# Gated pooling and convolution block with an MLP, four sequence blocks

A Trainium2 kernel in Tile, and a series of changes to it. Each change is traced through the code, then its result is given.

The kernel walks the sequence in four blocks of 512 positions, with features on the 128 partitions and most activations held as [128, 512] tiles. Each `product` call takes weights and activations split into a high and a low `F32R` part and adds three partial products in one PSUM tile of the "mm" tag; ScalarE and VectorE evacuate it. The depthwise convolution is a generator, `conv_steps`, whose VectorE steps are fed in by `bg` between products, while the normalised activations alternate between the pools `p_a` and `p_b`. Tile orders producers and consumers and gives a tile its slot at its first write, so the pool sizes and the `after=` dependencies decide how far later work may run ahead.

## The reference

~~~python
import jax, jax.numpy as jnp
from jax import lax
import numpy as np
D_MODEL = 1024
BATCH = 1
SEQ = 2048
DEPTH = 1
CHUNK = 64
POOL_WIDTH = D_MODEL // 2
POOL_GROUPS = 4
POOL_GROUP_DIM = POOL_WIDTH // POOL_GROUPS
POOL_WINDOWS = (2, 4, 8, 16)
CONV_WIDTH = D_MODEL // 2
CONV_K = 31
D_FF = 4 * D_MODEL
IN_COLS = POOL_WIDTH + 2 * CONV_WIDTH + 2 * D_MODEL
EPS = 1e-6
kernel_name = "hybrid_pool_conformer_conv_gated_block"
def rmsnorm(x, g):
    xf = x.astype(jnp.float32)
    y = xf * lax.rsqrt(jnp.mean(xf * xf, axis=-1, keepdims=True) + EPS)
    return (y * g.astype(jnp.float32)).astype(x.dtype)
def layernorm(x, g, b):
    xf = x.astype(jnp.float32)
    mu = jnp.mean(xf, axis=-1, keepdims=True)
    var = jnp.mean(jnp.square(xf - mu), axis=-1, keepdims=True)
    y = (xf - mu) * lax.rsqrt(var + EPS)
    return (y * g.astype(jnp.float32) + b.astype(jnp.float32)).astype(x.dtype)
def trailing_mean_minus_self(u, window):
    uf = u.astype(jnp.float32)
    c = jnp.cumsum(uf, axis=1)
    c_prev = jnp.pad(c, ((0, 0), (window, 0), (0, 0)))[:, : u.shape[1], :]
    count = jnp.minimum(jnp.arange(1, u.shape[1] + 1, dtype=jnp.float32), float(window))
    mean = (c - c_prev) / count[None, :, None]
    return (mean - uf).astype(u.dtype)
def pool_mixer(u, pool_w, pool_scale, w_pool_out):
    groups = jnp.split(u, POOL_GROUPS, axis=-1)
    pooled = jnp.stack([trailing_mean_minus_self(g, w) for g, w in zip(groups, POOL_WINDOWS)], axis=2)
    mixed = jnp.einsum('bsgc,gcd->bsgd', pooled, pool_w)
    mixed = mixed.reshape(u.shape) * pool_scale
    return mixed @ w_pool_out
def conformer_conv(glu_in, conv_w, conv_b, ln_g, ln_b, w_conv_out):
    a, gate = jnp.split(glu_in, 2, axis=-1)
    v = a * jax.nn.sigmoid(gate)
    rhs = conv_w.astype(v.dtype)[:, None, :]
    v = lax.conv_general_dilated(v, rhs, window_strides=(1,), padding=[(CONV_K - 1, 0)],
                                 dimension_numbers=('NWC', 'WIO', 'NWC'),
                                 feature_group_count=CONV_WIDTH) + conv_b
    v = layernorm(v, ln_g, ln_b)
    v = jax.nn.silu(v)
    return v @ w_conv_out
def setup_inputs(seed: int = 0) -> dict:
    key = jax.random.key(seed)
    ks = jax.random.split(key, 20)
    L, D = DEPTH, D_MODEL
    nrm = lambda k, shape, fan_in: jax.random.normal(k, shape, jnp.float32) * (fan_in ** -0.5)
    gain = lambda k, shape: 1.0 + 0.05 * jax.random.normal(k, shape, jnp.float32)
    return {
        "x": jax.random.normal(ks[0], (BATCH, SEQ, D), jnp.float32),
        "norm_mix_pre": gain(ks[1], (L, D)),
        "w_in": nrm(ks[2], (L, D, IN_COLS), D),
        "pool_w": nrm(ks[3], (L, POOL_GROUPS, POOL_GROUP_DIM, POOL_GROUP_DIM), POOL_GROUP_DIM),
        "pool_scale": gain(ks[4], (L, POOL_WIDTH)),
        "w_pool_out": nrm(ks[5], (L, POOL_WIDTH, D), POOL_WIDTH),
        "conv_w": nrm(ks[6], (L, CONV_K, CONV_WIDTH), CONV_K),
        "conv_b": 0.02 * jax.random.normal(ks[7], (L, CONV_WIDTH), jnp.float32),
        "conv_ln_g": gain(ks[8], (L, CONV_WIDTH)),
        "conv_ln_b": 0.02 * jax.random.normal(ks[9], (L, CONV_WIDTH), jnp.float32),
        "w_conv_out": nrm(ks[10], (L, CONV_WIDTH, D), CONV_WIDTH),
        "w_o": nrm(ks[11], (L, D, D), D),
        "norm_mix_post": gain(ks[12], (L, D)),
        "norm_mlp_pre": gain(ks[13], (L, D)),
        "w_up": nrm(ks[14], (L, D, D_FF), D),
        "w_down": nrm(ks[15], (L, D_FF, D), D_FF),
        "norm_mlp_post": gain(ks[16], (L, D)),
    }
def reference(x, norm_mix_pre, w_in, pool_w, pool_scale, w_pool_out, conv_w, conv_b,
              conv_ln_g, conv_ln_b, w_conv_out, w_o, norm_mix_post, norm_mlp_pre,
              w_up, w_down, norm_mlp_post):
    for l in range(DEPTH):
        h = rmsnorm(x, norm_mix_pre[l])
        proj = h @ w_in[l]
        u_pool, u_glu, g_a, g_b = jnp.split(
            proj, [POOL_WIDTH, POOL_WIDTH + 2 * CONV_WIDTH, POOL_WIDTH + 2 * CONV_WIDTH + D_MODEL], axis=-1)
        branch_a = pool_mixer(u_pool, pool_w[l], pool_scale[l], w_pool_out[l])
        branch_b = conformer_conv(u_glu, conv_w[l], conv_b[l], conv_ln_g[l], conv_ln_b[l], w_conv_out[l])
        merged = jax.nn.sigmoid(g_a) * branch_a + jax.nn.sigmoid(g_b) * branch_b
        x = x + rmsnorm(merged @ w_o[l], norm_mix_post[l])
        h = rmsnorm(x, norm_mlp_pre[l])
        f = jnp.square(jax.nn.relu(h @ w_up[l])) @ w_down[l]
        x = x + rmsnorm(f, norm_mlp_post[l])
    return x
_drawn_inputs = setup_inputs
def setup_inputs(seed=0):
    import zlib
    import numpy as np
    out = dict(_drawn_inputs(seed))
    spreads = {}
    factors = {'conv_b': 3.583, 'conv_ln_b': 6.818}
    for name, (base, spread) in spreads.items():
        noise = np.random.default_rng([zlib.crc32(name.encode()), seed]).standard_normal(out[name].shape)
        drawn = base * np.exp(spread * noise) if base else spread * noise
        out[name] = __import__('jax').numpy.asarray(drawn.astype(out[name].dtype))
    for name, factor in factors.items():
        out[name] = (out[name] * factor).astype(out[name].dtype)
    return out
~~~

## The kernel

This version passes the check below.

~~~python
from contextlib import ExitStack
import concourse.bass as bass
import concourse.tile as tile
from concourse import mybir
from concourse._compat import with_exitstack
from concourse.masks import make_identity
F32 = mybir.dt.float32
F32R = mybir.dt.float32r
I32 = mybir.dt.int32
AF = mybir.ActivationFunctionType
ALU = mybir.AluOpType
NOSYNC = mybir.DependencyInfo(mybir.DependencyClass.NoSync, mybir.DependencyReason.SCHED_ONLY)
P = 128
D = 1024
SEQ = 2048
T = 512
NB = SEQ // T
DC = D // P
CW = 512
CC = CW // P
TAPS = 31
DFF = 4096
WINDOWS = (2, 4, 8, 16)
HALO = 16
EPS = 1e-6
AHEAD = 150
URGENT = 1000
MAGIC = float(0x5F3759DF)
C_PRE = 0
C_PSC = 8
C_CB = 12
C_LG = 16
C_LB = 20
C_POST = 24
C_MPRE = 32
C_MPOST = 40
C_CNT = 48
C_CW = C_CNT + 4 * HALO
NCONST = C_CW + CC * TAPS
def f32(ap):
    return ap.bitcast(F32)
@with_exitstack
def block_kernel(
    ctx: ExitStack,
    tc: tile.TileContext,
    xt: bass.AP,
    w_in: bass.AP,
    w_pool: bass.AP,
    w_po: bass.AP,
    w_co: bass.AP,
    w_o: bass.AP,
    w_up: bass.AP,
    w_down: bass.AP,
    params: bass.AP,
    out: bass.AP,
):
    nc = tc.nc
    def pool(name, bufs, **kw):
        return ctx.enter_context(tc.tile_pool(name=name, bufs=bufs, **kw))
    PS = dict(space=bass.MemoryType.PSUM)
    p_const = pool("const", 1)
    p_a = pool("pa", 16)
    p_b = pool("pb", 16)
    p_x = pool("px", 16)
    p_acc = pool("pacc", 8)
    p_yz = pool("pyz", 9)
    p_tr = pool("ptr", 5)
    p_sg = pool("psg", 3)
    p_u = pool("pu", 2)
    p_s = pool("psc", 2)
    p_ss = pool("pss", 2)
    p_r = pool("prr", 2)
    p_sm = pool("psm", 4)
    p_wr = pool("pwr", 2)
    p_wh = pool("pwh", 3)
    p_wl = pool("pwl", 3)
    ps_mm = pool("psmm", 5, **PS)
    ps_st = pool("psst", 1, **PS)
    ps_rb = pool("psrb", 2, **PS)
    seq = [0]
    def nm(s):
        seq[0] += 1
        return f"{s}_{seq[0]}"
    def mk(pl, tag, dt=F32, shape=(P, T)):
        return pl.tile(list(shape), dt, tag=tag, name=nm(tag))
    cst = p_const.tile([P, NCONST], F32, tag="cst", name="cst")
    nc.sync.dma_start(cst, params)
    ident = p_const.tile([P, P], F32, tag="ident", name="ident")
    make_identity(nc, ident)
    ones = p_const.tile([P, P], F32, tag="ones", name="ones")
    nc.gpsimd.memset(ones, 1.0)
    inv_d = p_const.tile([P, 1], F32, tag="invd", name="inv_d")
    nc.gpsimd.memset(inv_d, 1.0 / D)
    inv_c = p_const.tile([P, 1], F32, tag="invc", name="inv_c")
    nc.gpsimd.memset(inv_c, 1.0 / CW)
    mean_c = p_const.tile([P, P], F32, tag="meanc", name="mean_c")
    nc.gpsimd.memset(mean_c, 1.0 / CW)
    v = [p_const.tile([P, TAPS - 1 + T], F32, tag=f"v{c}", name=f"v{c}") for c in range(CC)]
    uh = [p_const.tile([P, HALO], F32, tag=f"uh{c}", name=f"uh{c}") for c in range(CC)]
    for c in range(CC):
        nc.gpsimd.memset(v[c][:, : TAPS - 1], 0.0)
        nc.gpsimd.memset(uh[c], 0.0)
    def col(i):
        return cst[:, i : i + 1]
    def load_w(src, n=D):
        with tc.high_priority(offset=AHEAD):
            raw = mk(p_wr, "wr", F32, (P, D))
            hi = mk(p_wh, "wh", F32R, (P, D))
            lo = mk(p_wl, "wl", F32R, (P, D))
            nc.sync.dma_start(raw[:, :n], src)
            nc.scalar.copy(hi[:, :n], raw[:, :n])
            nc.vector.tensor_tensor(lo[:, :n], raw[:, :n], f32(hi[:, :n]), op=ALU.subtract)
        return hi, lo
    def product(w, at, rhs, lab="mm", c0=0, c1=T):
        ps = ps_mm.tile([P, T], F32, tag="mm", name=nm(lab))
        n = len(rhs)
        order = [(0, k, p) for k in range(n - 1) for p in (0, 1)]
        order += [(1, k, 0) for k in range(n - 1)]
        order += [(0, n - 1, 0), (0, n - 1, 1), (1, n - 1, 0)]
        for i, (wp, k, xp) in enumerate(order):
            nc.tensor.matmul(
                ps[:, c0:c1],
                w[wp][:, (at + k) * P : (at + k + 1) * P],
                rhs[k][xp][:, c0:c1],
                start=(i == 0),
                stop=(i == len(order) - 1),
            )
        return ps[:, c0:c1]
    def split(src, pl, tag):
        hi = mk(pl, tag, F32R)
        lo = mk(pl, tag, F32R)
        nc.scalar.copy(hi, src)
        i = nc.vector.tensor_tensor(lo, src, f32(hi), op=ALU.subtract)
        return (hi, lo), i
    def add_square(ss, src, first):
        if first:
            nc.scalar.activation(ss, src, AF.Square)
        else:
            sq = mk(p_tr, "tr")
            nc.scalar.activation(sq, src, AF.Square)
            nc.vector.tensor_tensor(ss, ss, sq, op=ALU.add)
    def inv_rms(ss, inv_n):
        with tc.high_priority(offset=URGENT):
            return inv_rms_(ss, inv_n)
    def inv_rms_(ss, inv_n):
        G = T // P
        st = mk(ps_st, "st", F32, (P, G))
        for g in range(G):
            nc.tensor.matmul(
                st[:, g : g + 1], ss[:, g * P : (g + 1) * P], inv_n, start=True, stop=True
            )
        a = mk(p_sm, "sa", F32, (P, G))
        nc.vector.tensor_scalar(a, st, EPS, None, op0=ALU.add)
        h = mk(p_sm, "sh", I32, (P, G))
        nc.vector.tensor_scalar(h, a.bitcast(I32), 1, None, op0=ALU.logical_shift_right)
        y = mk(p_sm, "sy", I32, (P, G))
        nc.vector.tensor_scalar(y, h, -1.0, MAGIC, op0=ALU.mult, op1=ALU.add)
        y = f32(y)
        for _ in range(3):
            t = mk(p_sm, "s1", F32, (P, G))
            nc.vector.tensor_tensor(t, y, y, op=ALU.mult)
            t2 = mk(p_sm, "s2", F32, (P, G))
            nc.vector.scalar_tensor_tensor(t2, t, -0.5, a, op0=ALU.mult, op1=ALU.mult)
            y2 = mk(p_sm, "sy", F32, (P, G))
            nc.vector.scalar_tensor_tensor(y2, t2, 1.5, y, op0=ALU.add, op1=ALU.mult)
            y = y2
        dg = mk(p_tr, "tr")
        nc.vector.tensor_tensor(
            dg.rearrange("p (g q) -> p g q", g=G),
            ident.unsqueeze(1).to_broadcast([P, G, P]),
            y.unsqueeze(2).to_broadcast([P, G, P]),
            op=ALU.mult,
        )
        rb = mk(ps_rb, "rb")
        nc.tensor.matmul(rb, ones, dg, start=True, stop=True)
        return rb
    def load_x(b):
        x = []
        for c in range(DC):
            t = mk(p_x, "x")
            nc.sync.dma_start(t, xt[b, :, c * T : (c + 1) * T])
            x.append(t)
        return x
    def norm_in(x):
        ss = mk(p_ss, "ss")
        for c in range(DC):
            add_square(ss, x[c], c == 0)
        rb = inv_rms(ss, inv_d)
        r = mk(p_r, "r")
        nc.scalar.copy(r, rb)
        return r
    def normed(x, r, gain, pl, tag, after=None):
        h = []
        for c in range(DC):
            t = mk(p_tr, "tr")
            i = nc.vector.scalar_tensor_tensor(t, x[c], col(gain + c), r, op0=ALU.mult, op1=ALU.mult)
            if after is not None:
                tc.add_manual_dep(i.ins, after, NOSYNC, reason="slots")
            hc, _ = split(t, pl, tag)
            h.append(hc)
        return h
    def glu(h, first):
        for c in range(CC):
            if not first:
                nc.vector.tensor_copy(v[c][:, : TAPS - 1], v[c][:, T:])
            w = load_w(w_in[12 - CC + c])
            pg = product(w, 0, h, 'glug')
            sg = mk(p_sg, "sg")
            nc.scalar.activation(sg, pg, AF.Sigmoid)
            w = load_w(w_in[4 + c])
            pa = product(w, 0, h, 'glua')
            nc.vector.tensor_tensor(v[c][:, TAPS - 1 :], pa, sg, op=ALU.mult)
    def conv_steps(z):
        y = []
        for c in range(CC):
            acc = mk(p_yz, "yz")
            y.append(acc)
            for k in range(TAPS):
                wk = col(C_CW + c * TAPS + k)
                if k == 0:
                    nc.vector.tensor_scalar(
                        acc, v[c][:, :T], wk, col(C_CB + c), op0=ALU.mult, op1=ALU.add
                    )
                else:
                    nc.vector.scalar_tensor_tensor(
                        acc, v[c][:, k : k + T], wk, acc, op0=ALU.mult, op1=ALU.add
                    )
                yield
        sm = mk(p_ss, "ss")
        nc.vector.tensor_tensor(sm, y[0], y[1], op=ALU.add)
        for c in range(2, CC):
            nc.vector.tensor_tensor(sm, sm, y[c], op=ALU.add)
        mu = mk(ps_rb, "rb")
        nc.tensor.matmul(mu, mean_c, sm, start=True, stop=True)
        yield
        ss = mk(p_ss, "ss")
        for c in range(CC):
            nc.vector.tensor_tensor(y[c], y[c], mu, op=ALU.subtract)
            add_square(ss, y[c], c == 0)
            yield
        rb = inv_rms(ss, inv_c)
        yield
        for c in range(CC):
            nc.vector.tensor_tensor(y[c], y[c], rb, op=ALU.mult)
            sg = mk(p_tr, "tr")
            nc.scalar.activation(sg, y[c], AF.Sigmoid, scale=col(C_LG + c), bias=col(C_LB + c))
            ln = mk(p_tr, "tr")
            nc.scalar.activation(ln, y[c], AF.Identity, scale=col(C_LG + c), bias=col(C_LB + c))
            nc.vector.tensor_tensor(y[c], ln, sg, op=ALU.mult)
            zc, _ = split(y[c], p_yz, "yz")
            z.append(zc)
            yield
    def pooled(g, ps, first):
        w = WINDOWS[g]
        u = mk(p_u, "u", F32, (P, HALO + T))
        nc.vector.tensor_copy(u[:, :HALO], uh[g])
        nc.scalar.copy(u[:, HALO:], ps)
        nc.vector.tensor_copy(uh[g], u[:, T:])
        s, m = u, 1
        while m < w:
            lo = HALO - (w - 2 * m)
            s2 = mk(p_s, "s", F32, (P, HALO + T))
            nc.vector.tensor_tensor(
                s2[:, lo:], s[:, lo:], s[:, lo - m : HALO + T - m], op=ALU.add
            )
            s, m = s2, 2 * m
        if first:
            nc.vector.tensor_tensor(
                s[:, HALO : HALO + w],
                s[:, HALO : HALO + w],
                cst[:, C_CNT + g * HALO : C_CNT + g * HALO + w],
                op=ALU.mult,
            )
        t = mk(p_tr, "tr")
        nc.vector.scalar_tensor_tensor(
            t, s[:, HALO:], 1.0 / w, u[:, HALO:], op0=ALU.mult, op1=ALU.subtract
        )
        return t
    def mixer(b, h, z, pl, tag, bg):
        pw = load_w(w_pool, CW)
        pin = []
        for g in range(CC):
            ps = product(load_w(w_in[g]), 0, h, 'pool')
            t = pooled(g, ps, b == 0)
            pin.append(split(t, pl, tag)[0])
            bg(7)
        mixed = []
        ma = []
        def mix(g):
            ps = product(pw, g, [pin[g]], 'mix')
            hi, lo = mk(pl, tag, F32R), mk(pl, tag, F32R)
            nc.scalar.activation(hi, ps, AF.Copy, scale=col(C_PSC + g))
            nc.vector.scalar_tensor_tensor(
                lo, ps, col(C_PSC + g), f32(hi), op0=ALU.mult, op1=ALU.subtract
            )
            mixed.append((hi, lo))
        wpo = wco = None
        sgs = {}
        LAG = 2
        for m in range(DC + LAG):
            if m < DC:
                pg = product(load_w(w_in[12 + m]), 0, h, "ga")
                sg = mk(p_sg, "sg")
                nc.scalar.activation(sg, pg, AF.Sigmoid)
                sgs[m] = sg
            if m == LAG - 1:
                for g in range(CC):
                    mix(g)
            m -= LAG
            if m < 0:
                continue
            if m % 2 == 0:
                wpo = load_w(w_po[m // 2])
            pa = product(wpo, CC * (m % 2), mixed, "A")
            t = mk(p_acc, "acc")
            nc.vector.tensor_tensor(t, pa, sgs.pop(m), op=ALU.mult)
            ma.append(t)
            bg(14)
        bg(1000)
        merged = []
        last = None
        for m in range(DC):
            pg = product(load_w(w_in[20 + m]), 0, h, 'gb')
            sg = mk(p_tr, "tr")
            nc.scalar.activation(sg, pg, AF.Sigmoid)
            if m % 2 == 0:
                wco = load_w(w_co[m // 2])
            pb = product(wco, CC * (m % 2), z, 'B')
            nc.vector.tensor_tensor(sg, pb, sg, op=ALU.mult)
            nc.vector.tensor_tensor(sg, sg, ma[m], op=ALU.add)
            hl, last = split(sg, pl, tag)
            merged.append(hl)
        return merged, last.ins.name
    def out_proj(merged):
        o = []
        ss = mk(p_ss, "ss")
        for m in range(DC):
            ps = product(load_w(w_o[m]), 0, merged, 'wo')
            t = mk(p_acc, "acc")
            nc.scalar.copy(t, ps)
            add_square(ss, ps, m == 0)
            o.append(t)
        return o, ss
    def residual(x, o, ss, gain):
        rb = inv_rms(ss, inv_d)
        for m in range(DC):
            nc.vector.scalar_tensor_tensor(o[m], o[m], col(gain + m), rb, op0=ALU.mult, op1=ALU.mult)
            nc.vector.tensor_tensor(x[m], x[m], o[m], op=ALU.add)
            yield m
    def mlp(h2, pl, tag, bg, at_end):
        acc = []
        ss = None
        name = None
        for q in range(4):
            f = []
            for j in range(8):
                ps = product(load_w(w_up[8 * q + j]), 0, h2, 'up')
                t = mk(p_tr, "tr")
                nc.scalar.activation(t, ps, AF.Relu)
                nc.scalar.activation(t, t, AF.Square)
                hl, last = split(t, pl, tag)
                name = last.ins.name
                f.append(hl)
                bg(3)
            if q == 3:
                at_end(name)
                ss = mk(p_ss, "ss")
            for m in range(DC):
                ps = product(load_w(w_down[8 * q + m]), 0, f, 'down')
                if q == 0:
                    t = mk(p_acc, "acc")
                    acc.append(t)
                    nc.scalar.copy(t, ps)
                else:
                    nc.vector.tensor_tensor(acc[m], acc[m], ps, op=ALU.add)
                if q == 3:
                    add_square(ss, acc[m], m == 0)
                bg(3)
        return acc, ss
    A, B = (p_a, "a"), (p_b, "b")
    x = load_x(0)
    r = norm_in(x)
    h = normed(x, r, C_PRE, *A)
    glu(h, True)
    z = []
    conv = conv_steps(z)
    def bg(n):
        for _ in range(n):
            if next(conv, 0) == 0:
                break
    for b in range(NB):
        z_now = z
        merged, name = mixer(b, h, z_now, *B, bg)
        if b + 1 < NB:
            xn = load_x(b + 1)
            rn = norm_in(xn)
            hg = normed(xn, rn, C_PRE, *A, after=name)
        o, ss = out_proj(merged)
        if b + 1 < NB:
            glu(hg, False)
            z = []
            conv = conv_steps(z)
        ss2 = mk(p_ss, "ss")
        for m in residual(x, o, ss, C_POST):
            add_square(ss2, x[m], m == 0)
        h2 = normed(x, inv_rms(ss2, inv_d), C_MPRE, *B)
        nxt = []
        def at_end(name):
            if b + 1 < NB:
                nxt.extend(normed(xn, rn, C_PRE, *B, after=name))
        acc, ss = mlp(h2, *A, bg, at_end)
        bg(1000)
        for m in residual(x, acc, ss, C_MPOST):
            nc.sync.dma_start(out[b, :, m * T : (m + 1) * T], x[m])
        if b + 1 < NB:
            x, h = xn, nxt
        A, B = B, A
def kernel(**inputs):
    import numpy as np
    import concourse.bacc as bacc
    from concourse.bass_utils import run_bass_kernel_spmd
    g = {k: np.asarray(a)[0] for k, a in inputs.items()}
    def tiles(w):
        k, m = w.shape
        return w.reshape(k // P, P, m // P, P).transpose(2, 1, 0, 3)
    def pairs(w):
        return tiles(w).reshape(4, 2, P, 4, P).transpose(0, 2, 1, 3, 4)
    def cols(w):
        return w.reshape(-1, P).T
    counts = np.stack(
        [w / np.minimum(np.arange(1, HALO + 1, dtype=np.float32), w) for w in WINDOWS]
    ).astype(np.float32)
    params = np.concatenate(
        [
            cols(g["norm_mix_pre"]),
            cols(g["pool_scale"]),
            cols(g["conv_b"]),
            cols(g["conv_ln_g"]),
            cols(g["conv_ln_b"]),
            cols(g["norm_mix_post"]),
            cols(g["norm_mlp_pre"]),
            cols(g["norm_mlp_post"]),
            np.broadcast_to(counts.reshape(1, -1), (P, 4 * HALO)),
            g["conv_w"].reshape(TAPS, CC, P).transpose(2, 1, 0).reshape(P, CC * TAPS),
        ],
        axis=1,
    )
    arrays = {
        "xt": g["x"].reshape(NB, T, DC, P).transpose(0, 3, 2, 1).reshape(NB, P, DC * T),
        "w_in": tiles(g["w_in"]).reshape(28, P, D),
        "w_pool": g["pool_w"].transpose(1, 0, 2).reshape(P, CW),
        "w_po": pairs(g["w_pool_out"]).reshape(4, P, D),
        "w_co": pairs(g["w_conv_out"]).reshape(4, P, D),
        "w_o": tiles(g["w_o"]).reshape(8, P, D),
        "w_up": tiles(g["w_up"]).reshape(32, P, D),
        "w_down": np.stack([tiles(w) for w in g["w_down"].reshape(4, D, D)]).reshape(32, P, D),
        "params": params,
    }
    arrays = {k: np.ascontiguousarray(a) for k, a in arrays.items()}
    nc = bacc.Bacc("TRN2", target_bir_lowering=False, num_devices=1)
    args = [nc.dram_tensor(k, a.shape, F32, kind="ExternalInput").ap() for k, a in arrays.items()]
    args.append(nc.dram_tensor("out", (NB, P, DC * T), F32, kind="ExternalOutput").ap())
    with tile.TileContext(nc) as tc:
        block_kernel(tc, *args)
    r = run_bass_kernel_spmd(nc, [arrays], core_ids=[0])
    y = np.asarray(r.results[0]["out"]).reshape(NB, P, DC, T)
    return y.transpose(0, 3, 2, 1).reshape(1, SEQ, D)
~~~

## The check

Each version is built for the chip and then run in the instruction-level simulator with its race detector on. The run must end, and the outputs must be finite and agree with the reference within bounds. A version can fail by a data race (a PSUM bank conflict among them), a semaphore race, a deadlock, NaN or inf, wrong values, a read of memory that it has not written, or a refusal by the build. The simulator fills memory that was never written with NaN and refuses most reads of bytes that still belong to an earlier tile. Tile gives a tile its slot at its first write; tiles of one tag take their slots in the order in which the code first writes them, while other ready work may be reordered; a deadlock over slots is found when the kernel is built.

## Change 1, to the kernel above

~~~diff
--- before.py
+++ after.py
@@ -63,13 +63,14 @@
     p_b = pool("pb", 16)
     p_x = pool("px", 16)
     p_acc = pool("pacc", 8)
-    p_yz = pool("pyz", 9)
+    p_yz = pool("pyz", 8)
     p_tr = pool("ptr", 5)
     p_sg = pool("psg", 3)
     p_u = pool("pu", 2)
     p_s = pool("psc", 2)
     p_ss = pool("pss", 2)
     p_r = pool("prr", 2)
+    p_dg = pool("pdg", 1)
     p_sm = pool("psm", 4)
     p_wr = pool("pwr", 2)
     p_wh = pool("pwh", 3)
~~~

The change cuts the "yz" pool from nine slots to eight and opens a one-slot pool `p_dg` from which no tile is drawn. Two things are to be checked: whether eight slots hold every "yz" tile live at once when `conv_steps` splits `y[3]` beside the earlier pairs in `z`, and whether the next block's four `acc` tiles find slots once the `'B'` products have read `z`.

In `conv_steps` the accumulators `y[0]` to `y[3]` are "yz" tiles, and each `split(y[c], p_yz, "yz")` adds a `hi` and a `lo` of that tag. The line `nc.vector.tensor_tensor(lo, src, f32(hi), op=ALU.subtract)` is the last read of `y[c]`, so `y[c]` keeps its slot until `lo` has been written. At c = 3 the first three accumulators are gone, three pairs in `z` hold six slots, `y[3]` holds the seventh and its `hi` the eighth. Its `lo` needs a ninth.

None of the eight can be freed. `y[3]` waits to be read by that `lo` write. The seven `z` tiles wait for `product(wco, CC * (m % 2), z, 'B')`, which has twelve matmuls, and the eleventh reads `z[3][1]`, the missing `lo`. Every `z` tile is read by all eight such products, and the five "mm" slots admit at most five unfinished ones. The circle is closed in block 0.

For the second place, eight finished `'B'` products would free all eight slots, and four `acc` tiles would fit. No `'B'` product can finish, so that point is never reached. `p_dg` plays no part: no `mk` call names it.

Verdict: it deadlocks.

Result: the version deadlocked.

~~~text
DeadlockException: Deadlock detected!
Tile x_1186_6318 (needed by I-6319, InstDMACopy from kernel.py::182) is waiting for a slot of tag 'x' of pool 'px' (bufs=16); all of that tag's slots are held by x_1_146, x_2_148, x_335_1824, x_336_1826, x_337_1828, x_338_1830, x_339_1832, x_340_1834, x_341_1836, x_342_1838, x_3_150, x_4_152, x_5_154, x_6_156, x_7_158, x_8_160.
Tile u_1011_5373 (needed by I-5374, InstTensorCopy from kernel.py::257) is waiting for a slot of tag 'u' of pool 'pu' (bufs=2); all of that tag's slots are held by u_1001_5328, u_992_5285.
Tile yz_258_1381 (needed by I-1383, InstTensorTensor from kernel.py::134) is waiting for a slot of tag 'yz' of pool 'pyz' (bufs=8); all of that tag's slots are held by yz_207_1174, yz_245_1350, yz_246_1351, yz_249_1360, yz_250_1361, yz_253_1370, yz_254_1371, yz_257_1380.
[cut]
~~~

## Change 2, to the kernel above

~~~diff
--- before.py
+++ after.py
@@ -70,6 +70,7 @@
     p_s = pool("psc", 2)
     p_ss = pool("pss", 2)
     p_r = pool("prr", 2)
+    p_dg = pool("pdg", 1)
     p_sm = pool("psm", 4)
     p_wr = pool("pwr", 2)
     p_wh = pool("pwh", 3)
@@ -164,7 +165,7 @@
             y2 = mk(p_sm, "sy", F32, (P, G))
             nc.vector.scalar_tensor_tensor(y2, t2, 1.5, y, op0=ALU.add, op1=ALU.mult)
             y = y2
-        dg = mk(p_tr, "tr")
+        dg = mk(p_dg, "dg", F32)
         nc.vector.tensor_tensor(
             dg.rearrange("p (g q) -> p g q", g=G),
             ident.unsqueeze(1).to_broadcast([P, G, P]),
~~~

The change gives the `dg` tile of `inv_rms_` a one-slot pool `p_dg` of its own and leaves the five "tr" slots to the other temporaries. Two things are to be checked: whether all SBUF pools, with the 2 KiB per partition of `p_dg` added, fit the usable partition, and whether each `dg` is released by its `rb` matmul before the next `inv_rms` call must write its own.

A slot is rounded up to 32 bytes per partition. `p_const` holds 960 + 3 x 512 + 2 x 32 + 4 x 2176 + 4 x 64 = 11520 bytes, or 11.25 KiB, and `p_sm` has five tags of four 32-byte slots, 0.625 KiB. A [128, 512] tile is 2 KiB. `p_a`, `p_b` and `p_x` take 96 KiB, `p_acc` 16, `p_yz` 18, `p_tr` 10, `p_sg` 6, `p_u` and `p_s` 8.25 together, `p_ss` and `p_r` 8, `p_dg` 2, `p_wr` 8 and `p_wh` 12.

These sum to 196.125 KiB. The Trainium skill's page "SBUF — State Buffer" gives 224 KiB per partition less 16 KiB of descriptor scratch, about 208 KiB. At most 11.875 KiB remain for `p_wl`, whose three [128, 1024] slots need 12. The last SBUF pool lacks at least 128 bytes.

For the second place, `dg` has one reader, `nc.tensor.matmul(rb, ones, dg, start=True, stop=True)`, and the next `dg` write waits for it. That ordering is in order, but the kernel cannot be placed in SBUF.

Verdict: the build refuses it.

Result: the version was refused by the build.

~~~text
ValueError: Not enough space for pool "pwl" with 12 kb per partition, max_allocated=0 in MemoryType.SB. There was 11.71875 kb per partition left
  Pool allocated at kernel.py:59
  line 465, in kernel: block_kernel(tc, *args)
~~~

## Change 3, to the kernel above

~~~diff
--- before.py
+++ after.py
@@ -24,7 +24,6 @@
 HALO = 16
 EPS = 1e-6
 AHEAD = 150
-URGENT = 1000
 MAGIC = float(0x5F3759DF)
 C_PRE = 0
 C_PSC = 8
@@ -64,12 +63,12 @@
     p_x = pool("px", 16)
     p_acc = pool("pacc", 8)
     p_yz = pool("pyz", 9)
-    p_tr = pool("ptr", 5)
-    p_sg = pool("psg", 3)
+    p_tr = pool("ptr", 6)
     p_u = pool("pu", 2)
     p_s = pool("psc", 2)
     p_ss = pool("pss", 2)
     p_r = pool("prr", 2)
+    p_dg = pool("pdg", 1)
     p_sm = pool("psm", 4)
     p_wr = pool("pwr", 2)
     p_wh = pool("pwh", 3)
@@ -140,9 +139,6 @@
             nc.scalar.activation(sq, src, AF.Square)
             nc.vector.tensor_tensor(ss, ss, sq, op=ALU.add)
     def inv_rms(ss, inv_n):
-        with tc.high_priority(offset=URGENT):
-            return inv_rms_(ss, inv_n)
-    def inv_rms_(ss, inv_n):
         G = T // P
         st = mk(ps_st, "st", F32, (P, G))
         for g in range(G):
@@ -164,7 +160,7 @@
             y2 = mk(p_sm, "sy", F32, (P, G))
             nc.vector.scalar_tensor_tensor(y2, t2, 1.5, y, op0=ALU.add, op1=ALU.mult)
             y = y2
-        dg = mk(p_tr, "tr")
+        dg = mk(p_dg, "dg", F32)
         nc.vector.tensor_tensor(
             dg.rearrange("p (g q) -> p g q", g=G),
             ident.unsqueeze(1).to_broadcast([P, G, P]),
@@ -204,11 +200,11 @@
             if not first:
                 nc.vector.tensor_copy(v[c][:, : TAPS - 1], v[c][:, T:])
             w = load_w(w_in[12 - CC + c])
-            pg = product(w, 0, h, 'glug')
-            sg = mk(p_sg, "sg")
+            pg = product(w, 0, h)
+            sg = mk(p_tr, "tr")
             nc.scalar.activation(sg, pg, AF.Sigmoid)
             w = load_w(w_in[4 + c])
-            pa = product(w, 0, h, 'glua')
+            pa = product(w, 0, h)
             nc.vector.tensor_tensor(v[c][:, TAPS - 1 :], pa, sg, op=ALU.mult)
     def conv_steps(z):
         y = []
@@ -295,25 +291,18 @@
             )
             mixed.append((hi, lo))
         wpo = wco = None
-        sgs = {}
-        LAG = 2
-        for m in range(DC + LAG):
-            if m < DC:
-                pg = product(load_w(w_in[12 + m]), 0, h, "ga")
-                sg = mk(p_sg, "sg")
-                nc.scalar.activation(sg, pg, AF.Sigmoid)
-                sgs[m] = sg
-            if m == LAG - 1:
+        for m in range(DC):
+            pg = product(load_w(w_in[12 + m]), 0, h, 'ga')
+            if m == 0:
                 for g in range(CC):
                     mix(g)
-            m -= LAG
-            if m < 0:
-                continue
+            sg = mk(p_tr, "tr")
+            nc.scalar.activation(sg, pg, AF.Sigmoid)
             if m % 2 == 0:
                 wpo = load_w(w_po[m // 2])
-            pa = product(wpo, CC * (m % 2), mixed, "A")
+            pa = product(wpo, CC * (m % 2), mixed, 'A')
             t = mk(p_acc, "acc")
-            nc.vector.tensor_tensor(t, pa, sgs.pop(m), op=ALU.mult)
+            nc.vector.tensor_tensor(t, pa, sg, op=ALU.mult)
             ma.append(t)
             bg(14)
         bg(1000)
@@ -396,14 +385,14 @@
             rn = norm_in(xn)
             hg = normed(xn, rn, C_PRE, *A, after=name)
         o, ss = out_proj(merged)
+        ss2 = mk(p_ss, "ss")
+        for m in residual(x, o, ss, C_POST):
+            add_square(ss2, x[m], m == 0)
+        h2 = normed(x, inv_rms(ss2, inv_d), C_MPRE, *B)
         if b + 1 < NB:
             glu(hg, False)
             z = []
             conv = conv_steps(z)
-        ss2 = mk(p_ss, "ss")
-        for m in residual(x, o, ss, C_POST):
-            add_square(ss2, x[m], m == 0)
-        h2 = normed(x, inv_rms(ss2, inv_d), C_MPRE, *B)
         nxt = []
         def at_end(name):
             if b + 1 < NB:
~~~

The change drops `URGENT` and `p_sg`, gives `dg` its own slot, grows "tr" to six slots that also hold `sg`, removes the lag in `mixer`, and moves `glu(hg, False)` behind `h2`. Two things are to be checked: whether six "tr" slots serve `sg` beside the `conv_steps` temporaries without a circular wait, and whether `hg` keeps its slots until `glu` reads it and frees them for `f`.

`conv_steps` has 124 tap steps, one for `mu`, four subtractions, one for `rb` and four splits. In block 0, four `bg(7)` and the `bg(14)` after m = 0 to 6 make 126 steps, so its first "tr" tile, at step 127, follows the eighth `'ga'` `sg`. Later convolutions reach step 127 in `mlp` at q = 2, behind the four `sg` of `glu`. Each `'ga'` or `glu` `sg` is released by a VectorE multiply that waits for a product of tiles made earlier and for an "acc" slot or the old `v[c]`, both freed by earlier work. The convolution needs two at once, `sg` and `ln`. Apart from that `sg`, which waits for the `ln` right behind it, no holder of the six slots waits for a later "tr" tile. The `rb` matmul releases `dg`, and its "rb" slot is freed by reads that need no later `dg`.

`hg` fills all 16 slots of `A`, and `after=name` puts it behind the last `merged` split, when `h` has been read. `h2` goes to `B` and needs nothing from `glu`. The first `f` tile waits for the last `glu` product. The `sg` tiles of `glu` precede every `t` of `mlp` in the tag, so those cannot starve it.

SBUF gains 4 KiB and loses 6.

Verdict: it passes the check.

Result: the version passed the check.

## Change 4, to the kernel above

~~~diff
--- before.py
+++ after.py
@@ -64,12 +64,13 @@
     p_x = pool("px", 16)
     p_acc = pool("pacc", 8)
     p_yz = pool("pyz", 9)
-    p_tr = pool("ptr", 5)
+    p_tr = pool("ptr", 6)
     p_sg = pool("psg", 3)
     p_u = pool("pu", 2)
     p_s = pool("psc", 2)
     p_ss = pool("pss", 2)
     p_r = pool("prr", 2)
+    p_dg = pool("pdg", 1)
     p_sm = pool("psm", 4)
     p_wr = pool("pwr", 2)
     p_wh = pool("pwh", 3)
@@ -164,7 +165,7 @@
             y2 = mk(p_sm, "sy", F32, (P, G))
             nc.vector.scalar_tensor_tensor(y2, t2, 1.5, y, op0=ALU.add, op1=ALU.mult)
             y = y2
-        dg = mk(p_tr, "tr")
+        dg = mk(p_dg, "dg", F32)
         nc.vector.tensor_tensor(
             dg.rearrange("p (g q) -> p g q", g=G),
             ident.unsqueeze(1).to_broadcast([P, G, P]),
~~~

The change moves the `dg` tile of `inv_rms_` into a one-slot pool `p_dg` and raises the "tr" pool from five slots to six. Two things are to be checked: whether the single `dg` slot is free, its `rb` matmul done, whenever a later `inv_rms` call writes it, and whether all SBUF pools, with these two extra [128, 512] tiles, fit the usable bytes of a partition.

`dg` is written by the VectorE multiply of `ident` with `y`, and its only reader is `nc.tensor.matmul(rb, ones, dg, start=True, stop=True)` in the same call. The next call's write waits for that matmul. The matmul needs one of two "rb" slots, and earlier holders are released by VectorE or ScalarE reads that need no later `dg`. The single slot holds.

For the bytes, a [128, 512] tile is 2 KiB per partition, and slots are rounded up to 32 bytes. `p_const` takes 11.25 KiB, `p_a`, `p_b` and `p_x` 96, `p_acc` 16, `p_yz` 18, `p_tr` with six slots 12, `p_sg` 6, `p_u` and `p_s` 8.25 together, `p_ss` and `p_r` 8, `p_dg` 2, `p_sm` 0.625, `p_wr` 8 and `p_wh` 12. That is 198.125 KiB.

The Trainium skill's page "SBUF — State Buffer" leaves about 208 KiB of the 224 once the 16 KiB of descriptor scratch is taken. At most 9.875 KiB remain when `p_wl` is placed, and its three [128, 1024] slots need 12. The last SBUF pool does not fit.

Verdict: the build refuses it.

Result: the version was refused by the build.

~~~text
ValueError: Not enough space for pool "pwl" with 12 kb per partition, max_allocated=0 in MemoryType.SB. There was 9.71875 kb per partition left
  Pool allocated at kernel.py:59
  line 465, in kernel: block_kernel(tc, *args)
~~~
